# A change to a kernel

A Trainium2 kernel in Tile for eight cores. Each change is traced through the code before it is run; then its result is given, and at the end why.

## The inputs

From the reference program:

~~~python
D_MODEL = 1024
BATCH = 1
SEQ = 1024
DEPTH = 1
N_ATT_HEADS = 8
ATT_HEAD_DIM = 128
ATT_WIDTH = N_ATT_HEADS * ATT_HEAD_DIM
KV_RANK = 256
IDX_HEADS = 8
IDX_DIM = 64
TOPK_MAX = 256
Q_BLOCK = 128
SSM_EXPAND = 2
D_INNER = SSM_EXPAND * D_MODEL
SSM_HEAD_DIM = 64
N_SSM_HEADS = D_INNER // SSM_HEAD_DIM
N_SSM_GROUPS = 4
HEADS_PER_GROUP = N_SSM_HEADS // N_SSM_GROUPS
D_STATE = 128
CONV_WIDTH = 4
CONV_DIM = D_INNER + 2 * N_SSM_GROUPS * D_STATE
CHUNK = 128
D_FF = 4 * D_MODEL
N_MOD = 6
EPS = 1e-6
IN_SPLITS = (ATT_WIDTH, KV_RANK, IDX_HEADS * IDX_DIM, IDX_DIM, IDX_HEADS,
             D_INNER, CONV_DIM, N_SSM_HEADS, D_MODEL, D_MODEL)
D_IN_PROJ = ATT_WIDTH + KV_RANK + IDX_HEADS * IDX_DIM + IDX_DIM + IDX_HEADS + D_INNER + CONV_DIM + N_SSM_HEADS + 2 * D_MODEL
kernel_name = "hybrid_dsa_ssd_adaln_block"
_drawn_inputs = setup_float32
def setup_float32(seed: int = 0) -> dict:
    key = jax.random.key(0)
    ks = jax.random.split(key, 24)
    L = DEPTH
    def nrm(k, shape, scale):
        return jax.random.normal(k, shape, jnp.float32) * scale
    dt_init = jnp.exp(jax.random.uniform(ks[12], (L, N_SSM_HEADS), jnp.float32,
                                         minval=math.log(1e-3), maxval=math.log(1e-1)))
    dt_bias = dt_init + jnp.log(-jnp.expm1(-dt_init))
    a_log = jnp.log(jax.random.uniform(ks[13], (L, N_SSM_HEADS), jnp.float32, minval=1.0, maxval=16.0))
    return {
        "x": nrm(ks[0], (BATCH, SEQ, D_MODEL), 1.0),
        "c": nrm(ks[1], (BATCH, D_MODEL), 1.0),
        "ada_w": nrm(ks[2], (L, D_MODEL, N_MOD * D_MODEL), D_MODEL ** -0.5),
        "ada_b": nrm(ks[3], (L, N_MOD * D_MODEL), 0.02),
        "norm_g": 1.0 + nrm(ks[4], (L, 4, D_MODEL), 0.05),
        "w_in": nrm(ks[5], (L, D_MODEL, D_IN_PROJ), D_MODEL ** -0.5),
        "kv_norm_g": 1.0 + nrm(ks[6], (L, KV_RANK), 0.05),
        "kidx_norm_g": 1.0 + nrm(ks[7], (L, IDX_DIM), 0.05),
        "w_uk": nrm(ks[8], (L, KV_RANK, N_ATT_HEADS, ATT_HEAD_DIM), KV_RANK ** -0.5),
        "w_uv": nrm(ks[9], (L, KV_RANK, N_ATT_HEADS, ATT_HEAD_DIM), KV_RANK ** -0.5),
        "conv_w": nrm(ks[10], (L, CONV_WIDTH, CONV_DIM), CONV_WIDTH ** -0.5),
        "conv_b": nrm(ks[11], (L, CONV_DIM), 0.02),
        "dt_bias": dt_bias,
        "a_log": a_log,
        "d_skip": 1.0 + nrm(ks[14], (L, N_SSM_HEADS), 0.1),
        "ssm_norm_g": 1.0 + nrm(ks[15], (L, D_INNER), 0.05),
        "w_o_att": nrm(ks[16], (L, ATT_WIDTH, D_MODEL), ATT_WIDTH ** -0.5),
        "w_o_ssd": nrm(ks[17], (L, D_INNER, D_MODEL), D_INNER ** -0.5),
        "w_out": nrm(ks[18], (L, D_MODEL, D_MODEL), D_MODEL ** -0.5),
        "w_up": nrm(ks[19], (L, D_MODEL, D_FF), D_MODEL ** -0.5),
        "w_down": nrm(ks[20], (L, D_FF, D_MODEL), D_FF ** -0.5),
    }
def setup_float32(seed=0):
    import zlib
    import numpy as np
    out = dict(_drawn_inputs(seed))
    spreads = {}
    factors = {'kv_norm_g': 4.764,
     'kidx_norm_g': 6.945,
     'conv_b': 23.885,
     'd_skip': 24.314,
     'ssm_norm_g': 7.73}
    for name, (base, spread) in spreads.items():
        noise = np.random.default_rng([zlib.crc32(name.encode()), seed]).standard_normal(out[name].shape)
        drawn = base * np.exp(spread * noise) if base else spread * noise
        out[name] = __import__('jax').numpy.asarray(drawn.astype(out[name].dtype))
    for name, factor in factors.items():
        out[name] = (out[name] * factor).astype(out[name].dtype)
    return out
def setup_inputs():
    return {k: jnp.asarray(v).astype(jnp.bfloat16) for k, v in setup_float32(0).items()}
~~~

## The kernel

This version passes the check below. Parts that the changes do not touch are left out, as marked.

~~~python
from concourse import mybir
import concourse.bass as bass
BF = mybir.dt.bfloat16
F32 = mybir.dt.float32
F16 = mybir.dt.float16
AX = mybir.AxisListType
ALU = mybir.AluOpType
ACT = mybir.ActivationFunctionType
EIGHT = ("core_a", "core_b", "hbm")
RG = [list(range(8))]
EPS = 1e-6
NEG = -30000.0
BIG = 59904.0
NA, NB = 7, 14
HD = mybir.dt.bfloat16
C_KV, C_QI, C_Z, C_XS, C_B, C_C, C_DT, C_GA, C_GS = 1024, 1280, 1864, 3912, 5960, 6472, 6984, 7016, 8040
def input_shard_spec():
    return {
        "x": (None, EIGHT, None),
        "c": (None, EIGHT),
        "ada_w": (None, EIGHT, None),
        "w_uk": (None, None, EIGHT, None),
        "w_uv": (None, None, EIGHT, None),
        "dt_bias": (None, EIGHT),
        "a_log": (None, EIGHT),
        "d_skip": (None, EIGHT),
    }
def kernel(tc, ins, outs):
    nc = tc.nc
    V, S, P, T, SP = nc.vector, nc.scalar, nc.gpsimd, nc.tensor, nc.sync
    pid = nc.partition_id()
    grp = pid // 2
    def dep(inst, on, why="order"):
        tc.add_manual_dep(
            inst.ins, on.ins.name,
            mybir.DependencyInfo(mybir.DependencyClass.Sync, mybir.DependencyReason.DATA),
            reason=why,
        )
    def coll(out, in_, stream=None, **kw):
        with tc.collective(replica_groups=RG, shared_outs=[out], sems=1, stream=stream) as cc:
            (r,) = cc.sems
            inc = cc.remote_dma_broadcast_einops(out, in_, remote_sem=r, **kw)
            cc.wait_inc(r, inc, acquire=[out])
    AG = dict(repeat="R p f -> S p R f")
    A2A = dict(rearrange="R p S f -> S p R f")
    from contextlib import ExitStack
    es = ExitStack()
    with es:
# ... lines 49 to 52 left out
        def big(n=1024, dt=F32):
            return pp.tile([128, n], dt, tag="big", bufs=2, name="big")
        def small(n=512, dt=F32):
            return pp.tile([128, n], dt, tag="small", bufs=4, name="small")
        def C(shape, dt, name):
            return cpool.tile(shape, dt, name=name)
        TAGS = {"rowb": "hT", "aE": "yv", "aT": "unsel", "mg": "kve", "mT": "msk", "xn": "qT", "h2T": "kT",
# ... lines 60 to 62 left out
        BUFS = {"raw": 2, "prT": 2, "k1": 4, "y1": 2}
        def A(shape, dt, name, bufs=1):
            tag = TAGS.get(name, name)
            return apool.tile(shape, dt, name=name, tag=tag, bufs=BUFS.get(tag, bufs))
        def ring(name):
            return wpool.tile([128, 8224], BF, tag="w", name=name)
# ... lines 69 to 73 left out
        xt = C([128, 1024], BF, "xt")
# ... lines 75 to 96 left out
        early = ring("early")
        hold = [None]
        identf = C([128, 128], F32, "identf")
        P.memset(identf[:], 0.0)
        P.affine_select(out=identf[:], in_=identf[:], compare_op=ALU.not_equal, fill=1.0, base=0,
                        pattern=[[-1, 128]], channel_multiplier=1)
        ident = C([128, 128], BF, "ident")
        V.tensor_copy(ident[:], identf[:])
        eps = C([128, 1], F32, "eps")
# ... lines 106 to 109 left out
        P.affine_select(out=tri[:], in_=ones[:], compare_op=ALU.is_ge, fill=0.0, base=0,
                        pattern=[[1, 128]], channel_multiplier=-1)
        strict = C([128, 128], F16, "strict")
        P.affine_select(out=strict[:], in_=ones[:], compare_op=ALU.is_gt, fill=0.0, base=0,
                        pattern=[[-1, 128]], channel_multiplier=1)
        wide = A([128, 1920], BF, "wide")
        V.memset(wide[:], BIG)
        P.affine_select(out=wide[:], in_=wide[:], compare_op=ALU.is_ge, fill=-BIG, base=896,
                        pattern=[[-1, 1920]], channel_multiplier=1)
# ... lines 119 to 132 left out
        def ada_part(wt, nt, first, **kw):
            ps = small()
            for i in range(nt):
                w, o = wt[i // 16], (i % 16) * 128
                T.matmul(ps[:, 2 * i:2 * i + 2], w[:, o:o + 128], chl[:], start=True, stop=True)
            mine = C([128, nt], F32, "amine%d" % first)
            red = V.tensor_reduce(mine[:], ps[:, 0:2 * nt].rearrange("p (t two) -> p t two", two=2), axis=AX.X, op=ALU.add)
            every = C([128, 8, nt], F32, "aevery%d" % first)
            coll(every[:], mine[:], **AG, **kw)
            return every, red
        def ada_sum(every, nt, first):
            res = C([128, nt], F32, "mod%d" % first)
            V.tensor_reduce(res[:], every[:].rearrange("p r f -> p f r"), axis=AX.X, op=ALU.add)
            V.tensor_tensor(res[:], res[:], cols[:, first:first + nt], op=ALU.add)
            return res
# ... lines 148 to 159 left out
        cols = C([128, 96], F32, "cols")
        V.tensor_copy(cols[:], pc[:, 0:96])
        def newton(ss, n, name):
            t = C([128, n], F32, name)
            xx = C([128, n], F32, name + "x")
            ti = C([128, n], mybir.dt.int32, name + "i")
            V.tensor_scalar(xx[:], ss, EPS, None, op0=ALU.add)
            V.tensor_scalar(ti[:], xx[:].bitcast(mybir.dt.int32), 1, None, op0=ALU.arith_shift_right)
            V.tensor_scalar(t[:].bitcast(mybir.dt.int32), ti[:], -1.0, float(0x5F3759DF), op0=ALU.mult, op1=ALU.add)
            u = C([128, n], F32, name + "u")
            for _ in range(3):
                V.tensor_tensor(u[:], t[:], t[:], op=ALU.mult)
                V.tensor_tensor(u[:], u[:], xx[:], op=ALU.mult)
                V.tensor_scalar(u[:], u[:], -0.5, 1.5, op0=ALU.mult, op1=ALU.add)
                V.tensor_tensor(t[:], t[:], u[:], op=ALU.mult)
            return t
        def rsq(ss, n, name):
            t = C([128, n], F32, name)
            S.activation(t[:], ss, ACT.Sqrt, bias=eps[:])
            V.reciprocal(t[:], t[:])
            return t
        def jk():
            return A([128, 1024], BF, "junk")
        junk = jk()
# ... lines 184 to 230 left out
        V.tensor_reduce(qsc[:, 0:1], pqi[:], axis=AX.X, op=ALU.max, apply_absolute_value=True)
        V.tensor_reduce(qsc[:, 1:2], pki[:, 64:72], axis=AX.X, op=ALU.max, apply_absolute_value=True)
        V.tensor_scalar(qsc[:, 0:2], qsc[:, 0:2], 1e-20, None, op0=ALU.max)
        V.reciprocal(qsc[:, 2:4], qsc[:, 0:2])
        V.tensor_scalar(qsc[:, 2:3], qsc[:, 2:3], 1.0 / 64, None, op0=ALU.mult)
        qit = A([128, 512], BF, "qit")
        S.activation(qit[:], pqi[:], ACT.Identity, scale=qsc[:, 2:3])
        wix = C([128, 8], F32, "wix")
        V.tensor_scalar(wix[:], pki[:, 64:72], qsc[:, 3:4], None, op0=ALU.mult)
        pt = small(512, BF)
        for j in range(4):
            T.transpose(pt[:, j * 128:(j + 1) * 128], qit[:, j * 128:(j + 1) * 128], ident[:])
        qiT = C([128, 4, 128], BF, "qiT")
        V.tensor_copy(qiT[:].rearrange("p j t -> p (j t)"), pt[:])
        dw = A([128, 8, 128], F16, "dw")
        for h in range(8):
            V.tensor_scalar(dw[:, h], ident[:], wix[:, h:h + 1], None, op0=ALU.mult)
        cwc = C([128, 4, 5], F32, "cwc")
        pcw = small(32, BF)
        for i in range(4):
            T.transpose(pcw[:, i * 8:i * 8 + 5], cw[:, i * 128:(i + 1) * 128], ident[0:5, 0:5])
        V.tensor_copy(cwc[:], pcw[:, 0:32].rearrange("p (i e) -> p i e", e=8)[:, :, 0:5])
        dI = C([128, 4, 128], BF, "dI")
        sz = early[:, 4096:6144].rearrange("p (c f) -> p c f", c=8)
        dtr = C([128, 8, 4], F32, "dtr")
        marks = {}
        def g_z():
            for c in range(8):
                ps = small()
                for k in range(8):
                    T.matmul(ps[:, 0:260], hT[:, c, k, :], w2z[:, k, :], start=k == 0, stop=k == 7)
                marks[c] = S.activation(sz[:, c], ps[:, 0:256], ACT.Silu)
                S.activation(dtr[:, c], ps[:, 256:260], ACT.Identity)
                yield
        xbcT = early[:, 0:4096].rearrange("p (i t) -> p i t", i=4)
        cdiag = [A([128, 2, 4, 128], BF, "cdiag") for _ in range(2)]
        for i in (2, 3, 0, 1):
            for tp in range(4):
                V.tensor_scalar(cdiag[i // 2][:, i % 2, tp], ident[:], cwc[:, i, tp:tp + 1], None, op0=ALU.mult)
        for h in range(4):
            P.tensor_scalar(dI[:, h], identf[:], hp[:, 2, h:h + 1], None, op0=ALU.mult)
        def g_xbc():
            later = None
# ... lines 274 to 278 left out
                def conv(j, i=i, raw=raw):
                    ps = small()
                    for tp in range(4):
                        T.matmul(ps[:], cdiag[i // 2][:, i % 2, tp], raw[:, 1 + tp + j * 512:1 + tp + (j + 1) * 512], start=tp == 0, stop=tp == 3)
                    S.activation(xbcT[:, i, j * 512:(j + 1) * 512], ps[:], ACT.Silu, bias=cwc[:, i, 4:5])
# ... lines 284 to 296 left out
        for _ in range(4):
            next(gz)
        hist = [marks[0], marks[1]]
        def paced(out, in_, on=None):
            d = SP.dma_start(out, in_)
            dep(d, hist[-2])
            if on is not None:
                dep(d, on)
            hist.append(d)
            return d
        paced(w2[:, :, 0:128], w_in[:, :, bass.ds(grp * 128 + C_B, 128)])
        paced(w2[:, :, 128:256], w_in[:, :, bass.ds(grp * 128 + C_C, 128)])
# ... lines 309 to 313 left out
        wuv = C([128, 2, 128], BF, "wuv")
        paced(wuv[:], ins["w_uv"][0].rearrange("(k p) h d -> p k (h d)", p=128))
        paced(w2[:, :, 772:900], w_in[:, :, bass.ds(pid * 128 + C_GA, 128)])
        paced(w2[:, :, 900:1028], w_in[:, :, bass.ds(pid * 128 + C_GS, 128)])
        segr = ring("segr")
        segs = segr[:, 0:4096].bitcast(F16).rearrange("p (c h l) -> p c h l", c=8, h=4)
        ada1 = [early[:, 6144:8192], segr[:, 4096:6144]]
        for i in range(2):
            paced(ada1[i], ins["ada_w"][0][:, 2048 + 2048 * i:4096 + 2048 * i])
        def wchunk(src, on=None):
            t = ring("w")[:, 0:8192].rearrange("p (k n) -> p k n", k=8)
            for q in range(4):
                paced(t[:, 2 * q:2 * q + 2], src[:, 2 * q:2 * q + 2], on if q == 0 else None)
            return t
        wos = ins["w_o_ssd"][0].rearrange("(j k p) n -> j p k n", p=128, k=8)
        w_os = [wchunk(wos[j]) for j in range(2)]
        w_oa = wchunk(ins["w_o_att"][0].rearrange("(k p) n -> p k n", p=128))
        wup = ins["w_up"][0].rearrange("(k p) (j n) -> j p k n", p=128, n=1024)
        wdn = ins["w_down"][0].rearrange("(j k p) n -> j p k n", p=128, k=8)
        acc = big()
        pend = []
        def accum():
            h, j, r = pend.pop(0)
            T.matmul(acc[:, j * 512:(j + 1) * 512], dw[:, h], r[:], start=h == 0, stop=h == 7)
# ... lines 338 to 354 left out
        for _ in gz:
# ... lines 356 to 372 left out
        def bisect(mid, i):
            V.tensor_scalar(msk[:], yv[:], mid, 0.0, op0=ALU.is_gt, op1=ALU.add, accum_out=bs[:, 2:3])
            V.tensor_scalar(bs[:, 2:3], bs[:, 2:3], 255.5, 0.5, op0=ALU.is_ge, op1=ALU.subtract)
            V.scalar_tensor_tensor(mid, bs[:, 2:3], w17[:, i:i + 1], mid, op0=ALU.mult, op1=ALU.add)
        gx = g_xbc()
        dA = C([128, 8, 4], F32, "dA")
        dA16 = C([128, 8, 4], F16, "dA16")
        ecs = C([128, 3, 8, 4], F32, "ecs")
        for i in range(4):
            bisect(bs[:, 0:1], i)
        V.tensor_tensor(dtr[:], dtr[:], hp[:, 0, :].unsqueeze(1).broadcast_to([128, 8, 4]), op=ALU.add)
        V.tensor_scalar(na[:], dtr2, -1.0, None, op0=ALU.mult)
        V.tensor_tensor(na[:], na[:], dtr2, op=ALU.min)
        S.activation(na[:], na[:], ACT.Exp)
        expa = C([128, 4], F32, "expa")
        S.activation(expa[:], hp[:, 1, :], ACT.Exp)
        next(gx)
        S.activation(na[:], na[:], ACT.Ln, bias=1.0)
        for i in range(4, NA):
            bisect(bs[:, 0:1], i)
            if i == 5:
                V.scalar_tensor_tensor(dts[:].rearrange("p c h -> p (c h)"), dtr2, 0.0, na[:], op0=ALU.max, op1=ALU.add)
                V.tensor_scalar(lnd[:], dts[:], 1e-37, None, op0=ALU.max)
                S.activation(lnd[:], lnd[:], ACT.Ln)
                V.scalar_tensor_tensor(dA[:], dts[:], -1.0, expa[:].unsqueeze(1).broadcast_to([128, 8, 4]), op0=ALU.mult, op1=ALU.mult)
                V.tensor_scalar(dA16[:], dA[:], -60000.0, None, op0=ALU.max)
        for c in range(8):
            P.tensor_tensor(segs[:, c], tri[:].unsqueeze(1).broadcast_to([128, 4, 128]),
                            dA16[:, c].unsqueeze(2).broadcast_to([128, 4, 128]), op=ALU.mult)
        for _ in gx:
            pass
        V.tensor_tensor(mx[:, 3:4], mx[:, 1:2], bs[:, 0:1], op=ALU.add)
        V.scalar_tensor_tensor(yv[:], acc[:], mx[:, 3:4], cm[:], op0=ALU.subtract, op1=ALU.min)
        for i in range(NA, NB):
            bisect(bs[:, 1:2], i)
        lohi = C([128, 3], F32, "lohi")
        V.scalar_tensor_tensor(lohi[:, 0:1], w17[:, NB - 1:NB], -1.5, bs[:, 1:2], op0=ALU.mult, op1=ALU.add)
        V.scalar_tensor_tensor(lohi[:, 1:2], w17[:, NB - 1:NB], 1.5, bs[:, 1:2], op0=ALU.mult, op1=ALU.add)
        V.tensor_scalar(msk[:], yv[:], lohi[:, 1:2], 0.0, op0=ALU.is_gt, op1=ALU.add, accum_out=lohi[:, 2:3])
        ge = A([128, 1024], BF, "ge")
        V.tensor_scalar(ge[:], yv[:], lohi[:, 0:1], None, op0=ALU.is_gt)
        V.tensor_scalar(lohi[:, 2:3], lohi[:, 2:3], -1.0, 256.5, op0=ALU.mult, op1=ALU.add)
        tie = A([128, 2, 1024], F16, "tie")
        pre, band = tie[:, 0], tie[:, 1]
        V.tensor_tensor_scan(pre, ge[:], msk[:], 0.0, op0=ALU.add, op1=ALU.subtract)
        V.tensor_tensor(band, ge[:], msk[:], op=ALU.subtract)
        V.tensor_scalar(pre, pre, lohi[:, 2:3], None, op0=ALU.is_lt)
        V.tensor_tensor(band, band, pre, op=ALU.mult)
        unsel = A([128, 1024], BF, "unsel")
        une = V.tensor_tensor(unsel[:], msk[:], band, op=ALU.is_equal)
        maskE = ring("maskE")[:, 0:8192].rearrange("p (r t) -> p r t", r=8)
        coll(maskE, unsel[:], stream="b", **AG)
        qT = A([128, 1024], BF, "qT")
        kT = A([128, 1024], BF, "kT")
        vv = A([128, 8, 128], BF, "vv")
        gm = [None]
        def g_fill():
            for j in range(2):
                ps = small()
                for k in range(8):
                    T.matmul(ps[:], w2q[:, k, :], hT[:, 4 * j:4 * j + 4, k, :], start=k == 0, stop=k == 7)
                    if k == 3:
                        yield
                S.activation(qT[:, j * 512:(j + 1) * 512], ps[:], ACT.Identity, scale=128.0 ** -0.5)
                yield
            for j in range(2):
                ps = small()
                for r in range(2):
                    T.matmul(ps[:], wuk[:, r], kve[:, 4 * j:4 * j + 4, r, :], start=r == 0, stop=r == 1)
                S.activation(kT[:, j * 512:(j + 1) * 512], ps[:], ACT.Identity)
                yield
            for j in range(2):
                ps = small()
                for b in range(4):
                    for r in range(2):
                        T.matmul(ps[:, b * 128:(b + 1) * 128], kve[:, 4 * j + b, r, :], wuv[:, r], start=r == 0, stop=r == 1)
                S.activation(vv[:, 4 * j:4 * j + 4].rearrange("p b d -> p (b d)"), ps[:], ACT.Identity)
                yield
            marks["ev1"], _ = ada_part(ada1, 32, 16, stream="b")
            gm[0] = segr[:, 6144:8192].rearrange("p (c f) -> p c f", c=8)
            for c in range(8):
                ps = small()
                for k in range(8):
                    T.matmul(ps[:, 0:256], hT[:, c, k, :], w2g[:, k, :], start=k == 0, stop=k == 7)
                S.activation(gm[0][:, c], ps[:, 0:256], ACT.Tanh, scale=0.5)
                yield
        state = A([128, 4, 64], F32, "state")
        pcs = small()
        for m, lh in enumerate((tri, strict, ones)):
            T.matmul(pcs[:, m * 32:(m + 1) * 32], lh[:], dA16[:].rearrange("p c h -> p (c h)"), start=True, stop=True)
        S.activation(ecs[:].rearrange("p m c h -> p (m c h)"), pcs[:, 0:96], ACT.Exp)
        w_end = C([128, 8, 4], F32, "w_end")
        stbs = {}
        cv = {}
        def bc(t):
            return t.unsqueeze(2).broadcast_to([128, 4, 64])
        def ssd_a(c):
            cs = slice(c * 128, (c + 1) * 128)
            pxt = small(512, BF)
            for i in (2, 0, 1):
                T.transpose(pxt[:, i * 128:(i + 1) * 128], xbcT[:, i, cs], ident[:])
            xtok = A([128, 384], BF, "xtok", bufs=2)
            S.activation(xtok[:], pxt[:, 0:384], ACT.Identity)
            xv = xtok[:, 0:256].rearrange("p (h e) -> p h e", e=64)
            xd = A([128, 4, 64], BF, "xd", bufs=2)
            P.tensor_tensor(xd[:], xv, bc(w_end[:, c]), op=ALU.mult)
            pseg = small()
            T.matmul(pseg[:], strict[:], segs[:, c].rearrange("p h l -> p (h l)"), start=True, stop=True)
            dec = A([128, 4, 128], BF, "dec")
            for h in range(4):
                S.activation(dec[:, h], pseg[:, h * 128:(h + 1) * 128], ACT.Exp, bias=lnd[:, c, h:h + 1])
            pcb = small()
            T.matmul(pcb[:, 0:128], xbcT[:, 2, cs], xbcT[:, 3, cs], start=True, stop=True)
            cbm = A([128, 128], BF, "cbm", bufs=2)
            V.tensor_tensor(cbm[:], pcb[:, 0:128], tri[:], op=ALU.mult)
            V.tensor_tensor(dec[:], dec[:], cbm[:].unsqueeze(1).broadcast_to([128, 4, 128]), op=ALU.mult)
            cv[c] = (xtok, xv, xd, dec)
        def ssd_s(c):
            xtok, xv, xd, dec = cv[c]
            pst = small()
            T.matmul(pst[:, 0:256], xtok[:, 256:384], xd[:].rearrange("p h e -> p (h e)"), start=True, stop=True)
            pv = pst[:, 0:256].rearrange("p (h e) -> p h e", e=64)
            if c == 0:
                V.tensor_copy(state[:], pv)
            else:
                V.tensor_tensor(state[:], state[:], pv, op=ALU.add)
            stbs[c + 1] = A([128, 256], BF, "stb", bufs=2)
            S.activation(stbs[c + 1][:], state[:].rearrange("p h e -> p (h e)"), ACT.Identity)
            if c < 6:
                P.tensor_tensor(state[:], state[:], bc(ecs[:, 2, c + 1]), op=ALU.mult)
        def ssd_b(c):
            cs = slice(c * 128, (c + 1) * 128)
            xtok, xv, xd, dec = cv[c]
            py = small()
            if c > 0:
                T.matmul(py[:, 256:512], xbcT[:, 3, cs], stbs[c][:], start=True, stop=True)
            for h in range(4):
                T.matmul(py[:, h * 64:(h + 1) * 64], dec[:, h], xv[:, h], start=True, stop=False)
                T.matmul(py[:, h * 64:(h + 1) * 64], dI[:, h], xv[:, h], start=False, stop=True)
            if c > 0:
                y1 = A([128, 4, 64], F32, "y1", bufs=2)
                V.tensor_tensor(y1[:], py[:, 256:512].rearrange("p (h e) -> p h e", e=64), bc(ecs[:, 0, c]), op=ALU.mult)
                y1f = y1[:].rearrange("p h e -> p (h e)")
                V.tensor_tensor(y1f, y1f, py[:, 0:256], op=ALU.add)
                P.tensor_tensor(sz[:, c], y1f, sz[:, c], op=ALU.mult)
            else:
                V.tensor_tensor(sz[:, c], py[:, 0:256], sz[:, c], op=ALU.mult)
        V.tensor_tensor(w_end[:], ecs[:, 1], dts[:], op=ALU.mult)
        am = A([128, 8, 128], BF, "am")
        sm = C([128, 8, 3], F32, "sm")
        prs = {}
        lastexp = [None]
        def att_a(b):
            n = 128 * (b + 1)
            ps = big()
            for o in range(0, n, 512):
                e = min(n, o + 512)
                T.matmul(ps[:, o:e], qT[:, b * 128:(b + 1) * 128], kT[:, o:e], start=True, stop=False)
                T.matmul(ps[:, o:e], negI[:], maskE[:, b, o:e], start=False, stop=True)
            V.tensor_reduce(sm[:, b, 0:1], ps[:, 0:n], axis=AX.X, op=ALU.max, negate=True)
            pr = A([128, 1028], BF, "pr")
            lastexp[0] = S.activation(pr[:, 0:n], ps[:, 0:n], ACT.Exp, bias=sm[:, b, 0:1], accum_out=sm[:, b, 1:2])
            prs[b] = pr
        prTs = {}
        def att_t(b):
            n = 128 * (b + 1)
            ptp = small(1024, BF)
            for i in range(b + 1):
                T.transpose(ptp[:, i * 128:(i + 1) * 128], prs[b][:, i * 128:(i + 1) * 128], ident[:])
            prTs[b] = A([128, 1024], BF, "prT")
            if b % 2:
                S.activation(prTs[b][:, 0:n], ptp[:, 0:n], ACT.Identity)
            else:
                V.tensor_copy(prTs[b][:, 0:n], ptp[:, 0:n])
        def att_v(b):
            po = small()
            for i in range(b + 1):
                T.matmul(po[:, 0:128], prTs[b][:, i * 128:(i + 1) * 128], vv[:, i], start=i == 0, stop=i == b)
            V.reciprocal(sm[:, b, 2:3], sm[:, b, 1:2])
            S.activation(am[:, b], po[:, 0:128], ACT.Identity, scale=sm[:, b, 2:3])
        fill = g_fill()
        def f(n):
            for _ in range(n):
                next(fill, None)
        f(4)
        ssd_a(0)
        f(2)
        for c in range(8):
            if c < 7:
                ssd_a(c + 1)
                f(1)
                ssd_s(c)
            f(1)
            ssd_b(c)
        f(100)
        yE = A([128, 8, 256], BF, "yE")
        coll(yE[:], sz, **A2A)
        gE = A([128, 8, 256], BF, "gE")
        coll(gE[:], gm[0], **A2A)
        def rowbc(v):
            ps = big()
            for k in range(8):
                T.matmul(ps[:, k * 128:(k + 1) * 128], rowv[:, v, k:k + 1].broadcast_to([128, 128]), identf[:], start=True, stop=True)
            S.activation(rowb[:, v], ps[:], ACT.Identity)
        junk = jk()
        ssg = C([128, 4], F32, "ssg")
        yT = early[:, 0:2048].rearrange("p (k t) -> p k t", k=16)
        pbh = []
        def g_wos():
            yEf = yE[:].rearrange("p r f -> p (r f)")
            for g in range(4):
                S.activation(junk[:, 0:512], yE[:, 2 * g:2 * g + 2].rearrange("p r f -> p (r f)"), ACT.Square, scale=512.0 ** -0.5, accum_out=ssg[:, g:g + 1])
            yield
            rig = newton(ssg[:], 4, "rig")
            for g in range(4):
                V.tensor_scalar(yE[:, 2 * g:2 * g + 2], yE[:, 2 * g:2 * g + 2], rig[:, g:g + 1], None, op0=ALU.mult)
            yield
            for q in range(4):
                ps = small(512, BF)
                for k in range(4):
                    T.transpose(ps[:, k * 128:(k + 1) * 128], yEf[:, (4 * q + k) * 128:(4 * q + k + 1) * 128], ident[:])
                V.tensor_tensor(yT[:, 4 * q:4 * q + 4], ps[:].rearrange("p (k t) -> p k t", t=128),
                                cols[:, 80 + 4 * q:84 + 4 * q].unsqueeze(2).broadcast_to([128, 4, 128]), op=ALU.mult)
                if q % 2:
                    yield
            pb = [small(), small()]
            pbh.extend(pb)
            for k in range(16):
                for j in range(2):
                    T.matmul(pb[j][:], yT[:, k], w_os[k // 8][:, k % 8, j * 512:(j + 1) * 512], start=k == 0, stop=k == 15)
                if k % 4 == 3:
                    yield
        wos_steps = g_wos()
        def w(n):
            for _ in range(n):
                next(wos_steps, None)
        mod1 = ada_sum(marks["ev1"], 32, 16)
        G2 = C([128, 8], F32, "G2")
        V.scalar_tensor_tensor(G2[:], mod1[:, 16:24], 1.0, cols[:, 64:72], op0=ALU.add, op1=ALU.mult)
        rowv = C([128, 2, 8], F32, "rowv")
        V.tensor_tensor(rowv[:, 0], mod1[:, 0:8], cols[:, 56:64], op=ALU.mult)
        V.tensor_tensor(rowv[:, 1], mod1[:, 24:32], cols[:, 72:80], op=ALU.mult)
        att_a(7)
        for b in range(6, -3, -1):
            if b >= 0:
                att_a(b)
            if b + 2 <= 7:
                att_v(b + 2)
            if b + 1 >= 0:
                att_t(b + 1)
            if b in (4, 3):
                w(1)
            if b in (1, 0):
                w(2)
        aE = A([128, 8, 128], BF, "aE")
        coll(aE[:], am[:], stream="b", **A2A)
        rowb = A([128, 2, 1024], F32, "rowb")
        rowbc(0)
        rowbc(1)
        w(10)
        dsq = C([128, 1], F32, "dsq")
        dep(S.activation(dsq[:], eps[:], ACT.Sqrt), lastexp[0])
        V.tensor_scalar(gE[:], gE[:], 0.5, 0.5, op0=ALU.mult, op1=ALU.add)
        w_ot = wchunk(ins["w_out"][0].rearrange("(k p) n -> p k n", p=128))
        wu = [None] * 4
        wd = [None] * 4
        order = [("u", 0), ("u", 1), ("d", 0), ("u", 2), ("d", 1), ("u", 3), ("d", 2), ("d", 3)]
        for kind, j in order:
            if kind == "u":
                wu[j] = wchunk(wup[j])
            else:
                wd[j] = wchunk(wdn[j])
        brs = A([128, 8, 128], F32, "brs")
        for j in range(2):
            V.tensor_tensor(brs[:, 4 * j:4 * j + 4], pbh[j][:].rearrange("p (r t) -> p r t", t=128), gE[:, 4 * j:4 * j + 4, 128:256], op=ALU.mult)
        def transpose8(src, name, evac):
            dst = A([128, 8, 128], BF, name)
            for q in range(2):
                ps = small(512, BF)
                for k in range(4):
                    T.transpose(ps[:, k * 128:(k + 1) * 128], src[:, (4 * q + k) * 128:(4 * q + k + 1) * 128], ident[:])
                evac(dst, ps, q)
            return dst
        def plain(dst, ps, q):
            o = dst[:, 4 * q:4 * q + 4].rearrange("p k t -> p (k t)")
            if q == 0:
                V.tensor_copy(o, ps[:])
            else:
                S.activation(o, ps[:], ACT.Identity)
        def proj(lhsT, w):
            ps = big()
            for k in range(8):
                for j in range(2):
                    T.matmul(ps[:, j * 512:(j + 1) * 512], lhsT[:, k], w[:, k, j * 512:(j + 1) * 512], start=k == 0, stop=k == 7)
            return ps
        aT = transpose8(aE[:].rearrange("p r f -> p (r f)"), "aT", plain)
        pa = proj(aT, w_oa)
        mg = A([128, 8, 128], BF, "mg")
        pav = pa[:].rearrange("p (r t) -> p r t", t=128)
        V.tensor_tensor(pav, pav, gE[:, :, 0:128], op=ALU.mult)
        V.tensor_tensor(mg[:], pav, brs[:], op=ALU.add)
        mT = transpose8(mg[:].rearrange("p r t -> p (r t)"), "mT", plain)
        py = proj(mT, w_ot)
        ss1 = C([128, 3], F32, "ss1")
        S.activation(junk[:], py[:], ACT.Square, scale=1.0 / 32, accum_out=ss1[:, 0:1])
        ri1 = rsq(ss1[:, 0:1], 1, "ri1")
        x1 = A([128, 1024], F32, "x1")
        V.scalar_tensor_tensor(x1[:], py[:], ri1[:], rowb[:, 0], op0=ALU.mult, op1=ALU.mult)
        V.tensor_tensor(x1[:], x1[:], xt[:], op=ALU.add)
        S.activation(junk[:], x1[:], ACT.Square, scale=1.0 / 32, accum_out=ss1[:, 1:2])
        ri2 = rsq(ss1[:, 1:2], 1, "ri2")
        xn = A([128, 1024], BF, "xn")
        V.tensor_scalar(xn[:], x1[:], ri2[:], None, op0=ALU.mult)
        def modev(dst, ps, q):
            for k in range(4):
                kk = 4 * q + k
                if k % 2 == 0:
                    V.tensor_scalar(dst[:, kk], ps[:, k * 128:(k + 1) * 128], G2[:, kk:kk + 1], mod1[:, 8 + kk:9 + kk], op0=ALU.mult, op1=ALU.add)
                else:
                    S.activation(dst[:, kk], ps[:, k * 128:(k + 1) * 128], ACT.Identity, bias=mod1[:, 8 + kk:9 + kk], scale=G2[:, kk:kk + 1])
        h2T = transpose8(xn[:], "h2T", modev)
        pd = big()
        uT = [None] * 4
        for kind, j in order:
            if kind == "u":
                uT[j] = A([128, 8, 128], BF, "uT", bufs=2)
                for q in range(2):
                    ps = small()
                    for f in range(4):
                        for k in range(8):
                            T.matmul(ps[:, f * 128:(f + 1) * 128], wu[j][:, k, (4 * q + f) * 128:(4 * q + f + 1) * 128], h2T[:, k],
                                     start=k == 0, stop=k == 7)
                    rl2 = A([128, 512], BF, "rl2", bufs=2)
                    S.activation(rl2[:], ps[:], ACT.Relu)
                    V.tensor_tensor(uT[j][:, 4 * q:4 * q + 4].rearrange("p f t -> p (f t)"), rl2[:], rl2[:], op=ALU.mult)
            else:
                for k in range(8):
                    for n in range(2):
                        T.matmul(pd[:, n * 512:(n + 1) * 512], uT[j][:, k], wd[j][:, k, n * 512:(n + 1) * 512],
                                 start=j == 0 and k == 0, stop=j == 3 and k == 7)
        S.activation(junk[:], pd[:], ACT.Square, scale=1.0 / 32, accum_out=ss1[:, 2:3])
        ri3 = rsq(ss1[:, 2:3], 1, "ri3")
        o32 = rowb[:, 1]
        V.scalar_tensor_tensor(o32, pd[:], ri3[:], rowb[:, 1], op0=ALU.mult, op1=ALU.mult)
        ob = A([128, 1024], BF, "ob")
        V.tensor_tensor(ob[:], o32, x1[:], op=ALU.add)
        oE = ring("oE")[:, 0:8192].rearrange("p (r t) -> p r t", r=8)
        coll(oE, ob[:], **AG)
        SP.dma_start(outs[0][0].rearrange("(r p) f -> p r f", p=128), oE)
~~~

## The check

Each version is built for the chip and then run in the instruction-level simulator with its race detector on. The run must end, and the outputs must be finite and agree with the reference within bounds. A version can fail by a data race, a semaphore race, a deadlock, NaN or inf, wrong values, a read of memory that it has not written, or a refusal by the build. The simulator fills memory that was never written with NaN and refuses most reads of bytes that still belong to an earlier tile. Tile gives a tile its slot at its first write; tiles of one tag take their slots in the order in which the code first writes them, while other ready work may be reordered; a deadlock over slots is found when the kernel is built.

## Change 1, to the kernel above

~~~diff
--- before.py
+++ after.py
@@ -251,7 +251,8 @@
             T.transpose(pcw[:, i * 8:i * 8 + 5], cw[:, i * 128:(i + 1) * 128], ident[0:5, 0:5])
         V.tensor_copy(cwc[:], pcw[:, 0:32].rearrange("p (i e) -> p i e", e=8)[:, :, 0:5])
         dI = C([128, 4, 128], BF, "dI")
-        sz = early[:, 4096:6144].rearrange("p (c f) -> p c f", c=8)
+        szx = early[:, 4096:6160].rearrange("p (c f) -> p c f", c=8)
+        sz = szx[:, :, 0:256]
         dtr = C([128, 8, 4], F32, "dtr")
         marks = {}
         def g_z():
@@ -317,7 +318,7 @@
         paced(w2[:, :, 900:1028], w_in[:, :, bass.ds(pid * 128 + C_GS, 128)])
         segr = ring("segr")
         segs = segr[:, 0:4096].bitcast(F16).rearrange("p (c h l) -> p c h l", c=8, h=4)
-        ada1 = [early[:, 6144:8192], segr[:, 4096:6144]]
+        ada1 = [early[:, 6160:8208], segr[:, 4096:6144]]
         for i in range(2):
             paced(ada1[i], ins["ada_w"][0][:, 2048 + 2048 * i:4096 + 2048 * i])
         def wchunk(src, on=None):
@@ -383,10 +384,10 @@
         V.tensor_tensor(dtr[:], dtr[:], hp[:, 0, :].unsqueeze(1).broadcast_to([128, 8, 4]), op=ALU.add)
         V.tensor_scalar(na[:], dtr2, -1.0, None, op0=ALU.mult)
         V.tensor_tensor(na[:], na[:], dtr2, op=ALU.min)
+        next(gx)
         S.activation(na[:], na[:], ACT.Exp)
         expa = C([128, 4], F32, "expa")
         S.activation(expa[:], hp[:, 1, :], ACT.Exp)
-        next(gx)
         S.activation(na[:], na[:], ACT.Ln, bias=1.0)
         for i in range(4, NA):
             bisect(bs[:, 0:1], i)
@@ -425,7 +426,6 @@
         qT = A([128, 1024], BF, "qT")
         kT = A([128, 1024], BF, "kT")
         vv = A([128, 8, 128], BF, "vv")
-        gm = [None]
         def g_fill():
             for j in range(2):
                 ps = small()
@@ -449,14 +449,17 @@
                 S.activation(vv[:, 4 * j:4 * j + 4].rearrange("p b d -> p (b d)"), ps[:], ACT.Identity)
                 yield
             marks["ev1"], _ = ada_part(ada1, 32, 16, stream="b")
-            gm[0] = segr[:, 6144:8192].rearrange("p (c f) -> p c f", c=8)
+            yield
+        gm = segr[:, 6144:8192].rearrange("p (c f) -> p c f", c=8)
+        def g_gate():
             for c in range(8):
                 ps = small()
                 for k in range(8):
                     T.matmul(ps[:, 0:256], hT[:, c, k, :], w2g[:, k, :], start=k == 0, stop=k == 7)
-                S.activation(gm[0][:, c], ps[:, 0:256], ACT.Tanh, scale=0.5)
+                S.activation(gm[:, c], ps[:, 0:256], ACT.Tanh, scale=0.5)
                 yield
         state = A([128, 4, 64], F32, "state")
+        junk = jk()
         pcs = small()
         for m, lh in enumerate((tri, strict, ones)):
             T.matmul(pcs[:, m * 32:(m + 1) * 32], lh[:], dA16[:].rearrange("p c h -> p (c h)"), start=True, stop=True)
@@ -497,9 +500,11 @@
             else:
                 V.tensor_tensor(state[:], state[:], pv, op=ALU.add)
             stbs[c + 1] = A([128, 256], BF, "stb", bufs=2)
-            S.activation(stbs[c + 1][:], state[:].rearrange("p h e -> p (h e)"), ACT.Identity)
+            P.tensor_copy(stbs[c + 1][:], state[:].rearrange("p h e -> p (h e)"))
             if c < 6:
                 P.tensor_tensor(state[:], state[:], bc(ecs[:, 2, c + 1]), op=ALU.mult)
+        def ssd_q(c):
+            S.activation(junk[:, 0:256], sz[:, c], ACT.Square, scale=512.0 ** -0.5, accum_out=szx[:, c, 256:258].bitcast(F32))
         def ssd_b(c):
             cs = slice(c * 128, (c + 1) * 128)
             xtok, xv, xd, dec = cv[c]
@@ -540,10 +545,7 @@
             for i in range(b + 1):
                 T.transpose(ptp[:, i * 128:(i + 1) * 128], prs[b][:, i * 128:(i + 1) * 128], ident[:])
             prTs[b] = A([128, 1024], BF, "prT")
-            if b % 2:
-                S.activation(prTs[b][:, 0:n], ptp[:, 0:n], ACT.Identity)
-            else:
-                V.tensor_copy(prTs[b][:, 0:n], ptp[:, 0:n])
+            V.tensor_copy(prTs[b][:, 0:n], ptp[:, 0:n])
         def att_v(b):
             po = small()
             for i in range(b + 1):
@@ -556,83 +558,76 @@
                 next(fill, None)
         f(4)
         ssd_a(0)
-        f(2)
+        f(100)
+        def att(i):
+            b = 7 - i
+            if 0 <= b:
+                att_a(b)
+        def att2(i):
+            b = 7 - i
+            if b + 2 <= 7:
+                att_v(b + 2)
+            if 0 <= b + 1 <= 7:
+                att_t(b + 1)
         for c in range(8):
             if c < 7:
                 ssd_a(c + 1)
-                f(1)
                 ssd_s(c)
-            f(1)
+            att(c)
             ssd_b(c)
-        f(100)
-        yE = A([128, 8, 256], BF, "yE")
-        coll(yE[:], sz, **A2A)
+            if c > 0:
+                ssd_q(c - 1)
+            att2(c)
+        ssd_q(7)
+        yE = A([128, 8, 258], BF, "yE")
+        coll(yE[:], szx, **A2A)
+        gg = g_gate()
+        next(gg)
+        att2(8)
+        next(gg)
+        att2(9)
+        aE = A([128, 8, 128], BF, "aE")
+        coll(aE[:], am[:], stream="b", **A2A)
+        for _ in gg:
+            pass
         gE = A([128, 8, 256], BF, "gE")
-        coll(gE[:], gm[0], **A2A)
-        def rowbc(v):
-            ps = big()
-            for k in range(8):
-                T.matmul(ps[:, k * 128:(k + 1) * 128], rowv[:, v, k:k + 1].broadcast_to([128, 128]), identf[:], start=True, stop=True)
-            S.activation(rowb[:, v], ps[:], ACT.Identity)
-        junk = jk()
-        ssg = C([128, 4], F32, "ssg")
-        yT = early[:, 0:2048].rearrange("p (k t) -> p k t", k=16)
-        pbh = []
-        def g_wos():
-            yEf = yE[:].rearrange("p r f -> p (r f)")
-            for g in range(4):
-                S.activation(junk[:, 0:512], yE[:, 2 * g:2 * g + 2].rearrange("p r f -> p (r f)"), ACT.Square, scale=512.0 ** -0.5, accum_out=ssg[:, g:g + 1])
-            yield
-            rig = newton(ssg[:], 4, "rig")
-            for g in range(4):
-                V.tensor_scalar(yE[:, 2 * g:2 * g + 2], yE[:, 2 * g:2 * g + 2], rig[:, g:g + 1], None, op0=ALU.mult)
-            yield
-            for q in range(4):
-                ps = small(512, BF)
-                for k in range(4):
-                    T.transpose(ps[:, k * 128:(k + 1) * 128], yEf[:, (4 * q + k) * 128:(4 * q + k + 1) * 128], ident[:])
-                V.tensor_tensor(yT[:, 4 * q:4 * q + 4], ps[:].rearrange("p (k t) -> p k t", t=128),
-                                cols[:, 80 + 4 * q:84 + 4 * q].unsqueeze(2).broadcast_to([128, 4, 128]), op=ALU.mult)
-                if q % 2:
-                    yield
-            pb = [small(), small()]
-            pbh.extend(pb)
-            for k in range(16):
-                for j in range(2):
-                    T.matmul(pb[j][:], yT[:, k], w_os[k // 8][:, k % 8, j * 512:(j + 1) * 512], start=k == 0, stop=k == 15)
-                if k % 4 == 3:
-                    yield
-        wos_steps = g_wos()
-        def w(n):
-            for _ in range(n):
-                next(wos_steps, None)
+        coll(gE[:], gm, stream="c", **A2A)
+        dsq = C([128, 1], F32, "dsq")
+        dep(S.activation(dsq[:], eps[:], ACT.Sqrt), lastexp[0])
         mod1 = ada_sum(marks["ev1"], 32, 16)
         G2 = C([128, 8], F32, "G2")
         V.scalar_tensor_tensor(G2[:], mod1[:, 16:24], 1.0, cols[:, 64:72], op0=ALU.add, op1=ALU.mult)
         rowv = C([128, 2, 8], F32, "rowv")
         V.tensor_tensor(rowv[:, 0], mod1[:, 0:8], cols[:, 56:64], op=ALU.mult)
         V.tensor_tensor(rowv[:, 1], mod1[:, 24:32], cols[:, 72:80], op=ALU.mult)
-        att_a(7)
-        for b in range(6, -3, -1):
-            if b >= 0:
-                att_a(b)
-            if b + 2 <= 7:
-                att_v(b + 2)
-            if b + 1 >= 0:
-                att_t(b + 1)
-            if b in (4, 3):
-                w(1)
-            if b in (1, 0):
-                w(2)
-        aE = A([128, 8, 128], BF, "aE")
-        coll(aE[:], am[:], stream="b", **A2A)
+        rvh = C([128, 2, 2, 8], BF, "rvh")
+        V.tensor_copy(rvh[:, 0], rowv[:])
+        V.tensor_tensor(rvh[:, 1], rowv[:], rvh[:, 0], op=ALU.subtract)
         rowb = A([128, 2, 1024], F32, "rowb")
-        rowbc(0)
-        rowbc(1)
-        w(10)
-        dsq = C([128, 1], F32, "dsq")
-        dep(S.activation(dsq[:], eps[:], ACT.Sqrt), lastexp[0])
-        V.tensor_scalar(gE[:], gE[:], 0.5, 0.5, op0=ALU.mult, op1=ALU.add)
+        def rowbc(v):
+            ps = big()
+            for k in range(8):
+                for e in range(2):
+                    T.matmul(ps[:, k * 128:(k + 1) * 128], rvh[:, e, v, k:k + 1].broadcast_to([128, 128]), ident[:], start=e == 0, stop=e == 1)
+            S.activation(rowb[:, v], ps[:], ACT.Identity)
+        ssg = C([128, 4], F32, "ssg")
+        yT = early[:, 0:2048].rearrange("p (k t) -> p k t", k=16)
+        yq = yE[:, :, 256:258].bitcast(F32).rearrange("p (g e) o -> p g (e o)", e=2)
+        V.tensor_reduce(ssg[:], yq, axis=AX.X, op=ALU.add)
+        rig = newton(ssg[:], 4, "rig")
+        for g in range(4):
+            V.tensor_scalar(yE[:, 2 * g:2 * g + 2, 0:256], yE[:, 2 * g:2 * g + 2, 0:256], rig[:, g:g + 1], None, op0=ALU.mult)
+        for q in range(4):
+            ps = small(512, BF)
+            for k in range(4):
+                kk = 4 * q + k
+                T.transpose(ps[:, k * 128:(k + 1) * 128], yE[:, kk // 2, (kk % 2) * 128:(kk % 2 + 1) * 128], ident[:])
+            V.tensor_tensor(yT[:, 4 * q:4 * q + 4], ps[:].rearrange("p (k t) -> p k t", t=128),
+                            cols[:, 80 + 4 * q:84 + 4 * q].unsqueeze(2).broadcast_to([128, 4, 128]), op=ALU.mult)
+        pb = [small(), small()]
+        for k in range(16):
+            for j in range(2):
+                T.matmul(pb[j][:], yT[:, k], w_os[k // 8][:, k % 8, j * 512:(j + 1) * 512], start=k == 0, stop=k == 15)
         w_ot = wchunk(ins["w_out"][0].rearrange("(k p) n -> p k n", p=128))
         wu = [None] * 4
         wd = [None] * 4
@@ -642,9 +637,10 @@
                 wu[j] = wchunk(wup[j])
             else:
                 wd[j] = wchunk(wdn[j])
+        V.tensor_scalar(gE[:], gE[:], 0.5, 0.5, op0=ALU.mult, op1=ALU.add)
         brs = A([128, 8, 128], F32, "brs")
         for j in range(2):
-            V.tensor_tensor(brs[:, 4 * j:4 * j + 4], pbh[j][:].rearrange("p (r t) -> p r t", t=128), gE[:, 4 * j:4 * j + 4, 128:256], op=ALU.mult)
+            V.tensor_tensor(brs[:, 4 * j:4 * j + 4], pb[j][:].rearrange("p (r t) -> p r t", t=128), gE[:, 4 * j:4 * j + 4, 128:256], op=ALU.mult)
         def transpose8(src, name, evac):
             dst = A([128, 8, 128], BF, name)
             for q in range(2):
@@ -659,30 +655,41 @@
                 V.tensor_copy(o, ps[:])
             else:
                 S.activation(o, ps[:], ACT.Identity)
+        def half(t, j):
+            return t[:, j * 512:(j + 1) * 512]
         def proj(lhsT, w):
-            ps = big()
-            for k in range(8):
-                for j in range(2):
-                    T.matmul(ps[:, j * 512:(j + 1) * 512], lhsT[:, k], w[:, k, j * 512:(j + 1) * 512], start=k == 0, stop=k == 7)
+            ps = [small(), small()]
+            for j in range(2):
+                for k in range(8):
+                    T.matmul(ps[j][:], lhsT[:, k], half(w[:, k], j), start=k == 0, stop=k == 7)
             return ps
+        def norm2(tiles, name):
+            ss = C([128, 3], F32, name + "s")
+            for j in range(2):
+                S.activation(junk[:, 0:512], tiles[j], ACT.Square, scale=1.0 / 32, accum_out=ss[:, j:j + 1])
+            V.tensor_tensor(ss[:, 2:3], ss[:, 0:1], ss[:, 1:2], op=ALU.add)
+            return rsq(ss[:, 2:3], 1, name)
         aT = transpose8(aE[:].rearrange("p r f -> p (r f)"), "aT", plain)
         pa = proj(aT, w_oa)
         mg = A([128, 8, 128], BF, "mg")
-        pav = pa[:].rearrange("p (r t) -> p r t", t=128)
-        V.tensor_tensor(pav, pav, gE[:, :, 0:128], op=ALU.mult)
-        V.tensor_tensor(mg[:], pav, brs[:], op=ALU.add)
+        for j in range(2):
+            pav = pa[j][:].rearrange("p (r t) -> p r t", t=128)
+            V.tensor_tensor(pav, pav, gE[:, 4 * j:4 * j + 4, 0:128], op=ALU.mult)
+            V.tensor_tensor(mg[:, 4 * j:4 * j + 4], pav, brs[:, 4 * j:4 * j + 4], op=ALU.add)
+        rowbc(0)
+        rowbc(1)
         mT = transpose8(mg[:].rearrange("p r t -> p (r t)"), "mT", plain)
         py = proj(mT, w_ot)
-        ss1 = C([128, 3], F32, "ss1")
-        S.activation(junk[:], py[:], ACT.Square, scale=1.0 / 32, accum_out=ss1[:, 0:1])
-        ri1 = rsq(ss1[:, 0:1], 1, "ri1")
         x1 = A([128, 1024], F32, "x1")
-        V.scalar_tensor_tensor(x1[:], py[:], ri1[:], rowb[:, 0], op0=ALU.mult, op1=ALU.mult)
-        V.tensor_tensor(x1[:], x1[:], xt[:], op=ALU.add)
-        S.activation(junk[:], x1[:], ACT.Square, scale=1.0 / 32, accum_out=ss1[:, 1:2])
-        ri2 = rsq(ss1[:, 1:2], 1, "ri2")
+        for j in range(2):
+            V.tensor_tensor(half(x1, j), py[j][:], half(rowb[:, 0], j), op=ALU.mult)
+        ri1 = norm2([py[0][:], py[1][:]], "ri1")
+        for j in range(2):
+            V.scalar_tensor_tensor(half(x1, j), half(x1, j), ri1[:], half(xt, j), op0=ALU.mult, op1=ALU.add)
+        ri2 = norm2([half(x1, 0), half(x1, 1)], "ri2")
         xn = A([128, 1024], BF, "xn")
-        V.tensor_scalar(xn[:], x1[:], ri2[:], None, op0=ALU.mult)
+        for j in range(2):
+            V.tensor_scalar(half(xn, j), half(x1, j), ri2[:], None, op0=ALU.mult)
         def modev(dst, ps, q):
             for k in range(4):
                 kk = 4 * q + k
@@ -691,13 +698,13 @@
                 else:
                     S.activation(dst[:, kk], ps[:, k * 128:(k + 1) * 128], ACT.Identity, bias=mod1[:, 8 + kk:9 + kk], scale=G2[:, kk:kk + 1])
         h2T = transpose8(xn[:], "h2T", modev)
-        pd = big()
+        pd = [small(), small()]
         uT = [None] * 4
         for kind, j in order:
             if kind == "u":
                 uT[j] = A([128, 8, 128], BF, "uT", bufs=2)
                 for q in range(2):
-                    ps = small()
+                    ps = big(512)
                     for f in range(4):
                         for k in range(8):
                             T.matmul(ps[:, f * 128:(f + 1) * 128], wu[j][:, k, (4 * q + f) * 128:(4 * q + f + 1) * 128], h2T[:, k],
@@ -706,16 +713,16 @@
                     S.activation(rl2[:], ps[:], ACT.Relu)
                     V.tensor_tensor(uT[j][:, 4 * q:4 * q + 4].rearrange("p f t -> p (f t)"), rl2[:], rl2[:], op=ALU.mult)
             else:
-                for k in range(8):
-                    for n in range(2):
-                        T.matmul(pd[:, n * 512:(n + 1) * 512], uT[j][:, k], wd[j][:, k, n * 512:(n + 1) * 512],
-                                 start=j == 0 and k == 0, stop=j == 3 and k == 7)
-        S.activation(junk[:], pd[:], ACT.Square, scale=1.0 / 32, accum_out=ss1[:, 2:3])
-        ri3 = rsq(ss1[:, 2:3], 1, "ri3")
+                for n in range(2):
+                    for k in range(8):
+                        T.matmul(pd[n][:], uT[j][:, k], half(wd[j][:, k], n), start=j == 0 and k == 0, stop=j == 3 and k == 7)
         o32 = rowb[:, 1]
-        V.scalar_tensor_tensor(o32, pd[:], ri3[:], rowb[:, 1], op0=ALU.mult, op1=ALU.mult)
+        for j in range(2):
+            V.tensor_tensor(half(o32, j), pd[j][:], half(rowb[:, 1], j), op=ALU.mult)
+        ri3 = norm2([pd[0][:], pd[1][:]], "ri3")
         ob = A([128, 1024], BF, "ob")
-        V.tensor_tensor(ob[:], o32, x1[:], op=ALU.add)
+        for j in range(2):
+            V.scalar_tensor_tensor(half(ob, j), half(o32, j), ri3[:], half(x1, j), op0=ALU.mult, op1=ALU.add)
         oE = ring("oE")[:, 0:8192].rearrange("p (r t) -> p r t", r=8)
         coll(oE, ob[:], **AG)
         SP.dma_start(outs[0][0].rearrange("(r p) f -> p r f", p=128), oE)
~~~

### Trace

1. Hunks in order.
 - `szx = early[:, 4096:6160]` as 8 rows of 258; `sz` becomes its first 256 columns.
 - `ada1[0]` moves to `early[:, 6160:8208]`.
 - `next(gx)` moves ahead of the `na` Exp.
 - `g_fill` loses the gate loop, which becomes `g_gate`; `gm` is a plain view of `segr`.
 - `junk = jk()` is allocated ahead of the SSD loop.
 - The `stb` copy moves from ScalarE to GpSimd; `ssd_q` adds a sum of squares in columns 256:258.
 - `att_t` evacuates on VectorE only.
 - Attention is interleaved with the SSD loop; `yE` is [128,8,258]; `aE` goes before `gE`, and `gE` uses stream "c".
 - `rowbc` uses a bf16 pair `rvh`; `ssg` is reduced from received sums; `g_wos` becomes straight code.
 - `proj`, `pd` and the norms are split into 512-column halves; `small` and `big(512)` swap roles in the FFN.

2. Do the new ranges in `early` fit? 8·258 = 2064 and 4096+2064 = 6160; 6160+2048 = 8208, within the 8224 columns of `ring`. `xbcT` ends at 4096 and `yT` at 2048, so printed views are disjoint apart from `yT` over `xbcT`, whose readers all precede it.

3. Is the fp32 view legal? `szx[:, c, 256:258].bitcast(F32)` starts at element 4096+258c+256. For c = 0 that is 4352, for c = 3 it is 5126, for c = 7 it is 6158: all even, so 4-byte aligned as the Trainium skill's SBUF page requires. The accumulator output is one fp32 per partition. The last ends at 6160, just below `ada1[0]`.

4. Who writes the sums before the collective reads them? `ssd_q(c - 1)` runs for c = 1..7, covering 0..6, and `ssd_q(7)` follows the loop. Each comes after the `ssd_b` that writes the gated `sz[:, c]`. All 2064 columns of `szx` are therefore written, and Tile orders the reads after the writes. The sum covers the same bf16 values that the old receiver squared.

5. Does the receiver's arithmetic match? `yE[:, :, 256:258].bitcast(F32)` is [128,8,1] with step 129 words; splitting 8 into (4,2) gives ranks 2g and 2g+1, the old pairs. Each term carries 1/512 from the scale, so two 256-column sums give the mean over 512. The merge `(e o)` has o = 1, so a single step of 129 describes it. Output `ssg` is [128,4], input [128,4,2]: reduction over the last axis fits. The transposes take `yE[:, kk // 2, ...]`; kk = 0, 7, 15 give ranks 0, 3, 7, always inside 256 columns.

6. Does shipping fp32 bits as bf16 matter? The DMA has equal dtypes on both sides, so bytes move unchanged. About one low half in 256 would read as a bf16 NaN or inf. No arithmetic instruction reads columns 256:258 as bf16: the scale uses `0:256`, the transposes stay inside 256. Whether a copy of such a pattern is itself objected to is not shown; this remains a residual risk.

7. Attention order. c = 0: `att_a(7)`, and `att2(0)` does nothing (9 and 8 out of range). c = 1: `att_a(6)`, `att_t(7)`. c = 2: `att_a(5)`, `att_v(7)`, `att_t(6)`. c = 7: `att_a(0)`, `att_v(2)`, `att_t(1)`. `att2(8)`: `att_v(1)`, `att_t(0)`; `att2(9)`: `att_v(0)`. All eight blocks occur, and two `pr` tiles are live at once exactly as in the old order. `am` is complete before the `aE` collective.

8. Are `qT`, `kT`, `vv` written before `att_a(7)`? `f(4)` runs the four `qT` steps and `f(100)` drains the rest, including `ada_part`. The extra `yield` is harmless. `maskE` is gathered earlier.

9. Can PSUM slots lock up? `small` holds 4 one-bank slots, `big` 2 two-bank slots. In the loop each `small` tile is evacuated by its own step with no wait on a later tile. Tail: `pb` takes two; `aT` two; `pa` reuses `pb`'s slots after `brs`, which waits only for `gE` and the matmuls. `mT` two, `py` two, `h2T` two, then `pd` two held through the FFN. The FFN's `ps` now uses `big(512)`, so nothing requests a third resident `small`. The two `rowbc` tiles are drained before the FFN.

10. Can SBUF tags lock up under the new interleaving? `rowb` shares `hT`: the last `hT` read is in `g_gate`, fully run before `rowbc`. `xn` shares `qT` and `h2T` shares `kT`, both after attention. `aE` on `yv` and `mg` on `kve` follow their last reads. `dec(c+1)` before `ssd_b(c)` is the old order. Lines 60 to 62 of `TAGS` are left out, so whether `am`, `pr` or the earlier `junk` shares a tag with an SSD tile cannot be seen; no printed line shows such a clash.

11. Ring slots. `gm` sits in `segr[:, 6144:8192]`, disjoint from `segs` (0:4096) and `ada1[1]` (4096:6144). `w2g` is now read later, but still ahead of every `wchunk` that follows `maskE`, so the ring order is unchanged.

12. GpSimd copy of `state`: SBUF to SBUF, legal. The next `P.tensor_tensor` on `state` keeps the same partitions per core, and Tile supplies the dependence on the VectorE add.

13. `rowbc` numerics: `rvh[:, 0]` is the bf16 part, `rvh[:, 1]` the remainder; both matmuls with `ident` are bf16, e = 0 start and e = 1 stop. Per the Trainium skill's PSUM page a start clears the bank's bits but not data; each column group finishes before the next one starts, so no sum is lost.

14. Halved groups. In `proj` each half has its own bank and runs k = 0..7. `pd[n]` starts at j = 0, k = 0 and stops at j = 3, k = 7; `order` visits d 0, 1, 2, 3, so the flags fit. The u matmuls between write other banks.

15. Norms. `x1 = py*rowb0`, then `x1*ri1 + xt`, equals the old product. `ri2` sums both halves, each scaled 1/1024. `o32` is multiplied in place, then `ob = o32*ri3 + x1`. Every VectorE instruction has at most one PSUM tensor input. `junk[:, 0:512]` is written only.

16. Streams: `gE` on "c" is independent of `yE` and `aE`, with distinct sources and destinations and its own wait. Whether "c" needs a declaration is not visible. `dsq` depends on `att_a(0)`, already issued, so no cycle. Of g_xbc only part is printed; moving `next(gx)` past two Exp calls changes no printed data.

17. Weighing: the riskiest new access is the fp32 sum packed in bf16 rows and shipped by the A2A; the `ssd_q(7)` line before `coll(yE[:], szx, **A2A)` closes its writes, and alignment closes its legality. What remains is possible rather than certain: a hidden tag clash giving a deadlock, or an objection to non-finite bit patterns. The forecast is a pass.

Verdict before the run: it passes the check (chance of passing: 70 in 100).

### Result

The version produced NaN or inf.

~~~text
concourse.bass_interp.WorkerFailure: Worker process crashed during simulation: 1 (exit code 1), 2 (exit code 1), 3 (exit code 1), 4 (exit code 1), 5 (exit code 1), 6 (exit code 1), 7 (exit code 1), 8 (exit code 1)
Worker 1 raised bass_rust.NonfiniteError: early_137 has 4 nan elements, 0.012112403100775194%
(The other workers' errors are in this exception's `raised`, and on stderr.)
~~~

## Trying a fix

Worker 1 reports 4 NaN elements at 0.0121124 per cent, so the checked access holds 33,024 = 128·258 elements: one destination's block of `szx` in `coll(yE[:], szx, **A2A)`. Step 6 left this risk open. `ssd_q` stores an fp32 sum in columns 256:258, but the send reads those columns as bf16. Column 256 is the low half, whose mantissa bits form a bf16 NaN or inf in about one case in 256. The changed `accum_out=` line and the wider collective set it off. Of the other workers only exit codes are printed. Both columns need real bf16 values. A head and remainder, as in `rvh`, keep one transfer and most of the precision; sending everything as fp32 would hide NaNs in even columns. No other printed send carries fp32 bits as bf16.

~~~diff
--- before.py
+++ after.py
@@ -504,6 +504,7 @@
             if c < 6:
                 P.tensor_tensor(state[:], state[:], bc(ecs[:, 2, c + 1]), op=ALU.mult)
+        ssq = C([128, 8], F32, "ssq")
         def ssd_q(c):
-            S.activation(junk[:, 0:256], sz[:, c], ACT.Square, scale=512.0 ** -0.5, accum_out=szx[:, c, 256:258].bitcast(F32))
+            S.activation(junk[:, 0:256], sz[:, c], ACT.Square, scale=512.0 ** -0.5, accum_out=ssq[:, c:c + 1])
         def ssd_b(c):
             cs = slice(c * 128, (c + 1) * 128)
@@ -580,4 +581,6 @@
             att2(c)
         ssd_q(7)
+        V.tensor_copy(szx[:, :, 256:257], ssq[:].unsqueeze(2))
+        V.tensor_tensor(szx[:, :, 257:258], ssq[:].unsqueeze(2), szx[:, :, 256:257], op=ALU.subtract)
         yE = A([128, 8, 258], BF, "yE")
         coll(yE[:], szx, **A2A)
@@ -613,6 +616,6 @@
         ssg = C([128, 4], F32, "ssg")
         yT = early[:, 0:2048].rearrange("p (k t) -> p k t", k=16)
-        yq = yE[:, :, 256:258].bitcast(F32).rearrange("p (g e) o -> p g (e o)", e=2)
-        V.tensor_reduce(ssg[:], yq, axis=AX.X, op=ALU.add)
+        V.tensor_reduce(ssq[:], yE[:, :, 256:258], axis=AX.X, op=ALU.add)
+        V.tensor_reduce(ssg[:], ssq[:].rearrange("p (g e) -> p g e", e=2), axis=AX.X, op=ALU.add)
         rig = newton(ssg[:], 4, "rig")
         for g in range(4):
~~~

Columns 256 and 257 now hold finite bf16 values, and their sum keeps about 16 bits of each partial sum. The receiver adds two columns per rank, then ranks 2g and 2g+1, giving the same four means. `ssq` costs 32 bytes per partition, and its reuse waits for the sender's reads. The space total is not printed, and everything after the first collective has not yet been simulated, so a hidden value fault or race remains possible. Chance of passing: 80 in 100.

The patched version passed the check.

The run confirms that two bf16 columns per rank carry the sum past every check, though it was not run on a chip. The patch removes the non-finite patterns that the check reports, giving up some precision and adding three VectorE instructions. The forecast's "everything after the first collective has not yet been simulated" is false: the sends of `every` and `maskE` come earlier in the code, and the failing send was that of `yE`. No other printed place needs mending.

## Why change 1 failed

The rule is that the checker screens what a push such as this one reads, by the type of the access, even if no arithmetic uses it so. The check's list of failures names NaN or inf; that this covers an intermediate buffer such as `early` comes from the message. Before the change, only columns 0:256 were sent, all true bf16 values, and the receiver squared them itself.

On a chip only the checker objects: by the Trainium skill's DMA page a plain copy moves bytes, casting only where dtypes differ, and the receiver reads the words as fp32 again (not run).

The trace in hindsight. Step 6 went wrong. It had the mechanism and the rate, then let them go because "No arithmetic instruction reads columns 256:258 as bf16", and weighed the objection to a copy as no more than a residual risk. The collective itself reads those columns as bf16: with `rearrange=` it is a push, so each core reads its own `szx`, a view of `early`, to send it. The check names NaN or inf as a failure apart from wrong values.

The count was never finished. Each core sends 8 · 128 = 1024 low halves, so about 4 non-finite patterns are expected per core and about 32 over eight cores. The 4 in the message lie in one destination's block, which has 128 low halves and half a pattern on average, so the equal number is a coincidence. Under a screen that reads by the access's dtype, a pass was practically excluded. Step 17 still called this "possible rather than certain", and it was wrong to treat completed writes and alignment as enough to make the packed sum safe to send.

Step 5 is right about the receiver's arithmetic, but it lies behind the failing send. Step 9 says `pa` reuses the slots of `pb`; the printed code shows only that it needs two free `small` slots. The tag clash that steps 10 and 17 leave open is no fault: the patched version changes no pool tag beyond adding the constant `ssq`, and it passes.

To carry over. When a change packs fp32 words into a bf16 tile and sends the tile in its bf16 type with a push, count the low halves sent and multiply by 1/256, since this checker reports NaN in a buffer that a push reads even if no arithmetic uses it as bf16.
